# A change to a kernel

A Trainium2 kernel in raw Bass. Each change is traced through the code before it is run; then its result is given, and at the end why.

## The inputs

From the reference program:

~~~python
D_MODEL = 1024
BATCH = 1
SEQ = 256
DEPTH = 1
GRID_W = 64
CTX_LEN = 256
FNET_DIM = 512
FNET_GROUPS = 4
FNET_GROUP_DIM = FNET_DIM // FNET_GROUPS
HG_DIM = 512
HG_HEADS = 4
HG_HEAD_DIM = HG_DIM // HG_HEADS
HG_CHUNK = 16
D_FF = 2816
CONV_K = 3
N_MOD = 6
EPS = 1e-6
OFF_FNET = 0
OFF_Q = OFF_FNET + FNET_DIM
OFF_FF = OFF_Q + HG_DIM
OFF_FB = OFF_FF + HG_DIM
OFF_I = OFF_FB + HG_DIM
OFF_G = OFF_I + HG_DIM
OFF_GA = OFF_G + HG_DIM
OFF_GB = OFF_GA + D_MODEL
IN_DIM = OFF_GB + D_MODEL
CHUNK = 64
N_PREV_CHUNKS = 8
BAND = N_PREV_CHUNKS + 1
D_MIX = D_MODEL
HEAD_DIM = 64
ATTN_WIDTH = D_MIX // 2
N_ATTN_HEADS = ATTN_WIDTH // HEAD_DIM
CONV_WIDTH = D_MIX // 4
POOL_WIDTH = D_MIX - ATTN_WIDTH - CONV_WIDTH
POOL_WINDOWS = (2, 4, 8, 16)
N_POOL_GROUPS = len(POOL_WINDOWS)
POOL_GROUP = POOL_WIDTH // N_POOL_GROUPS
REL_CLIP = 128
D_IN = 3 * ATTN_WIDTH + 3 * CONV_WIDTH + POOL_WIDTH
D_FF_2 = 4 * D_MODEL
NEG_INF = -1e30
_drawn_inputs = setup_inputs
def setup_inputs(seed=0):
    out = dict(first_inputs(seed))
    for name, value in second_inputs(seed + 1).items():
        if name != "x":
            out[name + "_2"] = value
    return out
def setup_inputs(seed=0):
    import zlib
    import numpy as np
    out = dict(_drawn_inputs(seed))
    spreads = {}
    factors = {'ctx': 8.0,
     'c_ctx': 8.0,
     'hg_lb': 8.0,
     'hg_onorm_g': 4.155,
     'ffn_conv_b': 7.899,
     'q_norm_g_2': 8.0,
     'k_norm_g_2': 8.0,
     'rel_bias_2': 6.403}
    for name, (base, spread) in spreads.items():
        noise = np.random.default_rng([zlib.crc32(name.encode()), seed]).standard_normal(out[name].shape)
        drawn = base * np.exp(spread * noise) if base else spread * noise
        out[name] = jnp.asarray(drawn.astype(out[name].dtype))
    for name, factor in factors.items():
        out[name] = (out[name] * factor).astype(out[name].dtype)
    return out
~~~

## The kernel

This version passes the check below. Parts that the changes do not touch are left out, as marked.

~~~python
import numpy as np
import concourse.bass as bass
from concourse import mybir
F32 = mybir.dt.float32
F32R = mybir.dt.float32r
U8 = mybir.dt.uint8
ALU = mybir.AluOpType
ACT = mybir.ActivationFunctionType
AX = mybir.AxisListType
P = 128
T = 256
D = 1024
KT = D // P
# ... lines 14 to 16 left out
EPS = 1e-6
LEVELS = [1, 2, 4, 8, 16, 32, 64]
# ... lines 19 to 26 left out
NV = _at
# ... lines 28 to 32 left out
NC = _at
class Queue:
    def __init__(self, sem):
        self.sem, self.count, self.ops, self.seen = sem, 0, [], {}
    def wait(self, *marks):
        for sem, value in marks:
            if self.seen.get(sem.name, 0) < value:
                self.seen[sem.name] = value
                self.ops.append(lambda e, s=sem, v=value: e.wait_ge(s, v))
    def do(self, fn):
        self.count += 1
        self.ops.append(lambda e, f=fn: f(e).then_inc(self.sem, 1))
        return self.sem, self.count
    def go(self, fn):
        self.ops.append(fn)
    def replay(self, e):
        for op in self.ops:
# ... lines 50 to 59 stand in the diff
        if 2 <= i < 10:
            plan += [("ada_hi", 2 * (i - 2), 2048), ("ada_hi", 2 * (i - 2) + 1, 2048)]
    for name, n in (("w_a", 2), ("w_b", 2), ("w_out", 4)):
        plan += [(name, i, 2048) for i in range(n)]
    for i in range(22):
        plan.append(("ffn_up", i, 2048))
        if i >= 5 and i % 2:
            plan.append(("ffn_down", (i - 5) // 2, 2048))
    plan += [("ffn_down", 9, 2048), ("ffn_down", 10, 2048)]
    for name, n in (("w_in_2", 10), ("w_out_2", 4)):
        plan += [(name, i, 2048) for i in range(n)]
    for i in range(16):
        plan.append(("w_mlp1", i, 2048))
        if i >= 2:
            plan.append(("w_mlp2", i - 2, 2048))
    return plan + [("w_mlp2", 14, 2048), ("w_mlp2", 15, 2048)]
def build(nc, io):
# ... lines 77 to 81 left out
    PE, SC, VE, PO, SY = (Queue(sem(n)) for n in ("pe_done", "act_done", "dve_done", "pool_done", "sp_done"))
# ... lines 83 to 86 left out
    def keep(name, shape, dt=F32):
        size = int(np.prod(shape[1:])) * (1 if dt == U8 else 4)
        t = place(name, shape, dt, cursor[0])
        cursor[0] += (size + 31) // 32 * 32
        return t
# ... lines 92 to 94 left out
    XR = keep("XR", [P, KT, T])
    con = keep("con", [P, NC])
    masks = keep("masks", [P, len(LEVELS), P], U8)
    vec = keep("vec", [P, NV])
    CB = keep("CB", [P, D])
    RC = keep("RC", [P, 64])
    ones = keep("ones", [P, T])
    eps = keep("eps", [P, 1])
    C2 = keep("C2", [P, KT, 2])
    MOD = keep("MOD", [P, 16, 2])
    warmed = keep("warmed", [P, 1])
    A1 = keep("A1", [P, KT, 2])
    MODX = keep("MODX", [P, 32])
    A2 = keep("A2", [P, KT])
    LBE = keep("LBE", [P, 8])
    LBM = keep("LBM", [P, 4])
    LB = keep("LB", [P, 4])
    LB1 = keep("LB1", [P, 4])
# ... lines 113 to 118 stand in the diff
    def v(name, i=0, n=None):
        a, w = VEC[name]
        return vec[:, a + i:a + i + (w if n is None else n)]
    def c(name):
        a, w = CON[name]
        return con[:, a:a + w]
    ident = c("ident")
    bank = [nc.alloc_psum_tensor(f"bank{i}", [P, 512], F32) for i in range(8)]
    freed = {i: [] for i in range(8)}
    ring = {"g": [0, 1, 2], "m": [3, 4, 5, 6, 7]}
    turn = {"g": 0, "m": 0}
    def claim(b):
        PE.wait(*freed[b])
        freed[b] = []
        return b
    def take(kind):
        turn[kind] += 1
        return claim(ring[kind][turn[kind] % len(ring[kind])])
    def load(eng, name, dst, src):
        s = sem(f"in_{name}")
        eng.go(lambda e: e.dma_start(dst, src).then_inc(s, 16))
        return s, 16
    CX = area("CX", [P, KT, T], 32)
    MASKF = area("MASKF", [P, len(LEVELS), P], 40)
# ... lines 143 to 158 stand in the diff
        order[(name, i)] = n
    slot_of = {}
    nsplit = [0]
    issued = [0]
    prepped = [0]
    def issue_loads(upto):
        while issued[0] < min(upto, len(plan)):
            n = issued[0]
            name, i, cols = plan[n]
            s = n % NRAW
            if n >= NRAW:
                SY.wait(*raw_free[n - NRAW])
            SY.go(lambda e, s=s, name=name, i=i, cols=cols:
                  e.dma_start(raw[s][:, 0:cols], io[name][i]).then_inc(s_raw[s], 16))
            n_raw[s] += 16
            arrived[n] = (s_raw[s], n_raw[s])
            issued[0] += 1
    def lo_engine(name, i):
        return PO if name in ("w_in", "w_a", "w_b", "w_out", "ffn_up", "ffn_down", "w_in_2", "w_out_2") else VE
    def prep(n):
        name, i, cols = plan[n]
        r = raw[n % NRAW]
        if name == "ada_hi":
            VE.wait(arrived[n], c_rows[0])
            for j in range(2):
                f = 2 * i + j
                m = VE.do(lambda e, j=j, f=f: e.tensor_tensor_reduce(
                    out=r[:, j * D:(j + 1) * D], in0=r[:, j * D:(j + 1) * D], in1=CB[:, :], scale=1.0, scalar=0.0,
                    op0=ALU.mult, op1=ALU.add, accum_out=MODX[:, f:f + 1]))
            side_done[i] = m
            raw_free[n] = [m]
            issue_loads(n + NRAW + 1)
            return
        s = nsplit[0] % NHI
        nsplit[0] += 1
        slot_of[n] = s
        h, l = whi[s], wlo[s]
        prev = hi_free.get(s, [])
        SC.wait(arrived[n], *prev)
# ... lines 198 to 206 stand in the diff
            prep(prepped[0])
            prepped[0] += 1
    side_done = {}
    def chunk(name, i):
        n = order[(name, i)]
        look, more = n, NHI - 1
        while more and look + 1 < len(plan):
# ... lines 214 to 220 stand in the diff
        hi_free[s] = [mark]
    def mm3(out, h, l, col, xh, xl, first, last):
        PE.go(lambda e: e.matmul(out, h[:, col:col + P], xh, start=first, stop=False, skip_group_check=True))
        PE.go(lambda e: e.matmul(out, h[:, col:col + P], xl, start=False, stop=False, skip_group_check=True))
        op = lambda e: e.matmul(out, l[:, col:col + P], xh, start=False, stop=last, skip_group_check=True)
        return PE.do(op) if last else PE.go(op)
    m_ones = PO.do(lambda e: e.memset(ones[:, :], 1.0))
    m_eps = PO.do(lambda e: e.memset(eps[:, :], EPS))
    one128 = ones[:, 0:P]
    issue_loads(NRAW)
    HN = area("HN", [P, 2, KT, T], 72)
    H1h = area("H1h", [P, 2, KT, T], 0, F32R)
# ... lines 233 to 244 stand in the diff
    def rstd_columns(b, n, width, at, after):
        SC.wait(after)
        m = SC.do(lambda e: e.activation(RC[:, at:at + n], bank[b][:, 0:n], ACT.Sqrt, bias=eps[:, 0:1],
                                         scale=1.0 / width))
# ... lines 249 to 258 stand in the diff
        return RC[:, i:i + 1].to_broadcast([P, P])
# ... lines 260 to 362 stand in the diff
    F = area("F", [P, 2, 2, NH, T], 32)
    K = area("K", [P, 2, 2, NH, T], 48)
    VT = area("VT", [P, 2, NH, T], 64)
    f_ready = {0: [], 1: []}
    vt_ready = []
# ... lines 368 to 388 left out
    MGh = area("MGh", [P, KT, T], 0, F32R)
    MGl = area("MGl", [P, KT, T], 16, F32R)
    kk, kc = {}, []
    def both_inputs(i):
        s, h, l = chunk("w_in", i)
        for j in range(2):
            b = take("g")
            for k in range(KT):
                PE.wait(his[1][k], h1[1][k])
                m = mm3(bank[b][:, :].rearrange("p (x t) -> p x t", x=2), h, l, (j * KT + k) * P,
                        H1h[:, :, k, :], H1l[:, :, k, :], k == 0, k == KT - 1)
            if j == 1:
                chunk_done(s, m)
# ... lines 402 to 408 stand in the diff
            else:
                a = SC.do(lambda e, src=src, d=d, head=head: e.activation(F[:, :, d, head, :], src, ACT.Sigmoid))
                VE.wait(a, lb_ready)
                f_ready[d].append(VE.do(lambda e, d=d, head=head: e.tensor_scalar(
                    F[:, :, d, head, :], F[:, :, d, head, :], LB1[:, head:head + 1], LB[:, head:head + 1],
                    ALU.mult, ALU.add)))
            freed[b].append(a)
        return m
    def ctx_decay():
        PO.wait(*h1_all)
        m_xs = [PO.do(lambda e: e.memset(XS[:, 0, :, T - 1:T], 1.0)),
                PO.do(lambda e: e.memset(XS[:, 1, :, 0:1], 1.0))]
        for x in (1, 0):
            for d in range(2):
                VE.wait(f_ready[d][-1])
                kk[x, d] = VE.do(lambda e, x=x, d=d: e.tensor_scalar(K[:, x, d, :, :], F[:, x, d, :, :], -1.0, 1.0,
                                                                     ALU.mult, ALU.add))
# ... lines 426 to 437 left out
    def evict(b, m, out, func=ACT.Copy, after=()):
        SC.wait(m, *after)
# ... lines 440 to 446 left out
    def transposes(srcs, outs, after, before):
        PE.wait(*after)
        done = []
# ... lines 450 to 486 left out
        marks["ks"] = VE.do(lambda e: e.tensor_tensor(KS[:, :, :], K[:, 0, 0, :, :], K[:, 0, 1, :, :], ALU.add))
    def diagonal():
        PE.wait(marks["ks"], *marks["q"])
        marks["a"] = []
        for t in range(2):
            b = take("m")
            cols = slice(t * P, (t + 1) * P)
# ... lines 494 to 505 left out
    def level(li):
# ... lines 507 to 510 left out
        for t in range(2):
            b = take("m")
            cols = slice(t * P, (t + 1) * P)
# ... lines 514 to 550 left out
    def level_wide():
        PE.wait(*marks["qf"], *marks["kf"])
        marks["aw"] = []
        for d in range(2):
            b = take("m")
            ks, ts = (slice(0, P), slice(P, T)) if d == 0 else (slice(P, T), slice(0, P))
# ... lines 557 to 617 left out
    def fourier_1():
        PE.wait(*marks["fu"])
        marks["t1"] = []
        for t in range(2):
            for gp in range(2):
# ... lines 623 to 627 left out
                marks["t1"].append(evict(b, m, flat(T1[:, t, 2 * gp:2 * gp + 2, :]),
                                         after=[marks["state_pe"]]))
# ... lines 630 to 649 left out
    for i in range(20):
        if 2 <= i < 8:
            m = h1c_done = both_inputs(i)
        else:
            s, h, l = chunk("w_in", i)
            b = take("g")
            for k in range(KT):
                PE.wait(his[0][k], h1[0][k])
# ... lines 658 to 670 left out
        elif i < 12:
            marks["sg"] = evict(b, m, flat(SG[:, 2 * (i - 10):2 * (i - 10) + 2, :]), ACT.Silu,
                                after=[marks["state_pe"]])
# ... lines 674 to 719 left out
    def gated(b, m, g, ready, f):
        VE.wait(m, ready)
# ... lines 722 to 731 left out
    mg = {}
    for i in range(2):
        for jp, (b, m) in enumerate(quad("w_b", i, YHh, YHl)):
# ... lines 735 to 737 left out
            s = VE.do(lambda e, f=f: e.tensor_tensor(GA[:, f:f + 2, :], GA[:, f:f + 2, :], GB[:, f:f + 2, :],
                                                     ALU.add))
            SC.wait(s, hx_done)
            a = SC.do(lambda e, f=f: e.activation(MGh[:, f:f + 2, :], GA[:, f:f + 2, :], ACT.Copy))
            VE.wait(a)
            y = VE.do(lambda e, f=f: e.tensor_tensor(MGl[:, f:f + 2, :], GA[:, f:f + 2, :],
                                                     MGh[:, f:f + 2, :].bitcast(F32), ALU.subtract))
            mg[f] = mg[f + 1] = [a, y]
    mod_ready = {}
    def mods(a, n):
        prep_upto(max(order[("ada_hi", i)] for i in range(a // 2, (a + n) // 2)))
        VE.wait(side_done[(a + n) // 2 - 1])
        mod_ready[a] = VE.do(lambda e: e.tensor_tensor(MODX[:, a:a + n], MODX[:, a:a + n], v("ada_b", 16 + a, n),
# ... lines 751 to 782 stand in the diff
        hs = []
        for k in range(KT + 1):
            if k < KT:
                t = VE.do(lambda e, k=k: e.scalar_tensor_tensor(tmp[:, k, :], XR[:, k, :], gain[:, k:k + 1],
                                                                bank[b][:, 0:T], ALU.mult, ALU.mult))
                SC.wait(t)
                if shift is None:
                    hs.append(SC.do(lambda e, k=k: e.activation(xh[:, k, :], tmp[:, k, :], ACT.Copy)))
                else:
                    hs.append(SC.do(lambda e, k=k: e.activation(xh[:, k, :], tmp[:, k, :], ACT.Identity,
                                                                bias=shift[:, k:k + 1])))
                if k == KT - 1:
                    freed[b].append(t)
            if k and shift is None:
                PO.wait(hs[k - 1])
                out.append([hs[k - 1], PO.do(lambda e, k=k - 1: e.tensor_tensor(
                    xl[:, k, :], tmp[:, k, :], xh[:, k, :].bitcast(F32), ALU.subtract))])
            elif k:
                VE.wait(hs[k - 1])
# ... lines 802 to 834 stand in the diff
    SY.wait(merge_done)
    bias_in = load(SY, "bias", BI[:, :, :], io["bias"])
    pw_in = load(SY, "pool_w", PW[:, :, :], io["pool_w"])
    NA = 8
    AH = area("AH", [P, NA, T], 0, F32R)
# ... lines 840 to 842 left out
    AT = [area(f"AT{i}", [P, T], 62 + i) for i in range(2)]
# ... lines 844 to 846 left out
    acc = [claim(b) for b in (4, 5, 6, 7)]
# ... lines 848 to 859 left out
    def convolve(i):
# ... lines 861 to 863 left out
        prev = [mid, mid]
        for dr, dc in taps:
            for s in range(2):
# ... lines 867 to 871 left out
                VE.wait(prev[s])
# ... lines 873 to 876 left out
    def gate(i):
        SC.wait(conv_done[i][0])
        silu_done[i] = SC.do(lambda e: e.activation(SI[i % 2][:, :], Y[i % 4][:, 0, :], ACT.Silu))
    def gated_high(i):
        at = AT[i % 2]
# ... lines 882 to 884 left out
        SC.wait(m, merge_done, *a_read.get(i - NA, []))
        ah_done[i] = SC.do(lambda e: e.activation(AH[:, i % NA, :], at[:, :], ACT.Copy))
    def gated_low(i):
        at = AT[i % 2]
        VE.wait(ah_done[i], *a_read.get(i - NA, []))
        a_done[i] = [ah_done[i], VE.do(lambda e: e.tensor_tensor(
            AL[:, i % NA, :], at[:, :], AH[:, i % NA, :].bitcast(F32), ALU.subtract))]
    def contract(name, j, xh, xl, slots, ready, last, tell):
        s, h, l = chunk(name, j)
        ends = last == 2 * j + 1
        blocks_ = [(kk_, f) for kk_ in range(2) for f in range(KT)]
        if ends:
            blocks_ = [(kk_, f) for fp in range(4) for kk_ in range(2) for f in (2 * fp, 2 * fp + 1)]
        for n, (kk_, f) in enumerate(blocks_):
            k = 2 * j + kk_
            PE.wait(*ready[k])
            m = mm3(bank[acc[f // 2]][:, f % 2 * T:(f % 2 + 1) * T], h, l, (kk_ * KT + f) * P,
                    xh[:, k % slots, :], xl[:, k % slots, :], k == 0 and f % 2 == 0, ends and n % 4 == 3 or n == 15)
            if ends and n % 4 == 3:
                tell(n // 4, m)
        chunk_done(s, m)
        return m
    def down(j):
# ... lines 908 to 924 stand in the diff
        if i >= 2:
            gated_high(i - 2)
        if i < 22:
            convolve(i)
        if i >= 2:
            gated_low(i - 2)
        if 1 <= i < 23:
            gate(i - 1)
        if i == 22:
            warm(ACT.Sqrt)
# ... lines 935 to 947 stand in the diff
    t = SC.do(lambda e: e.activation(RC[:, 0:4], RC[:, 0:4], ACT.Sqrt))
    VE.wait(t)
    r12 = VE.do(lambda e: e.reciprocal(RC[:, 0:4], RC[:, 0:4]))
    b2 = take("m")
    rs2 = rows(b2, [wide(2), wide(3)], r12)
    b1 = take("m")
    rs1 = rows(b1, [wide(0), wide(1)], r12)
# ... lines 955 to 960 left out
    for f in range(KT):
        x = VE.do(lambda e, f=f: e.scalar_tensor_tensor(XR[:, f, :], XR[:, f, :], v("final_g", f, 1),
                                                        bank[b1][:, 0:T], ALU.mult, ALU.mult))
    freed[b1].append(x)
# ... lines 965 to 972 left out
    MXh = area("MXh", [P, KT, T], 40, F32R)
    MXl = area("MXl", [P, KT, T], 48, F32R)
# ... lines 975 to 984 left out
    def qk_columns(i):
        PE.wait(qk_sq[i], con_in)
# ... lines 987 to 995 left out
    def qk_norm(i):
        b = take("m")
        at = 16 + 8 * i
        PE.wait(qk_rc[i], con_in)
        for n in range(8):
            half = slice(64 * (n % 2), 64 * (n % 2) + 64)
            col = RC[:, at + n:at + n + 1].to_broadcast([P, 64])
# ... lines 1003 to 1010 left out
    S = [S0, S1]
    probs = {}
    def scores(g):
# ... lines 1014 to 1016 left out
        ready = []
# ... lines 1018 to 1034 left out
        VE.wait(*ready)
# ... lines 1036 to 1039 left out
        for t in range(2):
            for n in range(4 * g, 4 * g + 4):
                ex = SC.do(lambda e, t=t, n=n, g=g: e.activation(
                    S[t][:, n, :], S[t][:, n, :], ACT.Exp, bias=MX[:, 8 * t + n:8 * t + n + 1],
                    accum_out=SM[:, 8 * g + 4 * t + n % 4:8 * g + 4 * t + n % 4 + 1]))
        probs[g] = ex
    def probabilities(g):
        VE.wait(probs[g])
        rc = VE.do(lambda e: e.reciprocal(SM[:, 8 * g:8 * g + 8], SM[:, 8 * g:8 * g + 8]))
        VE.wait(rc)
        probs["n", g] = [VE.do(lambda e, t=t: e.tensor_tensor(
            S[t][:, 4 * g:4 * g + 4, :], S[t][:, 4 * g:4 * g + 4, :],
            SM[:, 8 * g + 4 * t:8 * g + 4 * t + 4].unsqueeze(2).to_broadcast([P, 4, P * (t + 1)]), ALU.mult))
            for t in range(2)]
# ... lines 1054 to 1070 left out
        for n, (f, src, w) in enumerate(groups):
# ... lines 1072 to 1078 left out
    def pool_product():
        PE.wait(pool_m["m"], pw_in)
        b = take("m")
        for f in range(2):
            m = PE.do(lambda e, f=f: e.matmul(bank[b][:, f * T:(f + 1) * T], PW[:, f, :], PM[:, f, :], start=True,
                                              stop=True))
        VE.wait(m)
        for f in range(2):
            y = VE.do(lambda e, f=f: e.tensor_scalar(UP[:, f, :], bank[b][:, f * T:(f + 1) * T],
                                                     v("pool_scale", f, 1), None, ALU.mult))
        freed[b].append(y)
        mix[6] = mix[7] = to_mix(UP[:, :, :], 6, 2, y)
# ... lines 1091 to 1108 left out
    def to_mix(src, k, n, after):
        SC.wait(after, *h3[-1])
        a = SC.do(lambda e: e.activation(MXh[:, k:k + n, :], src, ACT.Copy))
        VE.wait(a)
        return [a, VE.do(lambda e: e.tensor_tensor(MXl[:, k:k + n, :], src, MXh[:, k:k + n, :].bitcast(F32),
                                                   ALU.subtract))]
    for i in range(10):
        b, m = pair_when("w_in_2", i, H3h, H3l, h3)
        pp[i] = evict(b, m, flat(PP[:, 2 * i:2 * i + 2, :]), after=[down_done])
        if i < 4:
            SC.wait(pp[i], *([qk_cols[i - 2]] if i >= 2 else []))
            qk_sq[i] = SC.do(lambda e, i=i: e.activation(SQq[i % 2][:, :, :], PP[:, 2 * i:2 * i + 2, :], ACT.Square))
        if 2 <= i < 6:
            qk_norm(i - 2)
        if 1 <= i < 5:
            qk_columns(i - 1)
        if i == 6:
            srcs = [[PP[:, 8 + n, t * P:(t + 1) * P] for n in range(4)] for t in range(2)]
            vv = transposes(srcs, [flat(VV[:, t, :, :]) for t in range(2)], [pp[4], pp[5]], [down_done, x])
# ... lines 1128 to 1141 stand in the diff
        b = take("m")
        for j in range(2):
            for par in range(2):
                h = 2 * (2 * tp + j) + par
                n = HORDER.index(h)
                o = bank[b][64 * par:64 * par + 64, j * T:(j + 1) * T]
                w = [VV[:, t, h // 2, 64 * par:64 * par + 64] for t in range(2)]
                PE.go(lambda e, o=o, w=w, n=n: e.matmul(o[:, 0:P], w[0], PT[:, 0, n, :], start=True, stop=True))
                PE.go(lambda e, o=o, w=w, n=n: e.matmul(o[:, P:T], w[0], PT[:, 1, n, :], start=True, stop=False))
                m = PE.do(lambda e, o=o, w=w, n=n: e.matmul(o[:, P:T], w[1], PT[:, 2, n, :], start=False, stop=True))
        src = bank[b][:, :].rearrange("p (a t) -> p a t", a=2)
        mix[2 * tp] = mix[2 * tp + 1] = to_mix(src, 2 * tp, 2, m)
        freed[b].append(mix[2 * tp][1])
    SQ3 = area("SQ3", [P, KT, T], 72)
    TMP3 = area("TMP3", [P, KT, T], 0)
# ... lines 1157 to 1174 stand in the diff
    FL = area("FL", [P, NF, T], 32, F32R)
    FR = [area(f"FR{i}", [P, 2, T], 88 + 2 * i) for i in range(2)]
    FQ = [area(f"FQ{i}", [P, 2, T], 92 + 2 * i) for i in range(2)]
    f_done, f_read = {}, {}
    fr_free = [[], []]
    ring["m"] = [3]
    acc = [claim(b) for b in (4, 5, 6, 7)]
    s_out = sem("stores")
    def mlp_out(i, m):
        x = add_to_x(acc[i], m, 2 * i, None)
        SY.wait(x)
        SY.go(lambda e: e.dma_start(io["out"][:, 2 * i:2 * i + 2, :], XR[:, 2 * i:2 * i + 2, :]).then_inc(s_out, 16))
    def mlp_up(i):
        b, m = pair_when("w_mlp1", i, H4h, H4l, h4)
        fr, fq = FR[i % 2], FQ[i % 2]
        at = 2 * i % NF
# ... lines 1191 to 1195 left out
        SC.wait(q, out2_done, *f_read.get(i - NF // 2, []))
# ... lines 1197 to 1207 left out
    SY.wait((s_out, 64))
# ... lines 1209 to 1214 left out
def tiles(w, ft, order=None):
    k, n = w.shape
    b = w.reshape(k // P, P, n // P, P).transpose(2, 1, 0, 3)
    if order is not None:
        b = b[order]
    if ft:
        b = b.reshape(-1, ft, P, k // P, P).transpose(0, 2, 1, 3, 4)
        return np.ascontiguousarray(b.reshape(b.shape[0], P, -1))
    b = b.transpose(2, 1, 0, 3).reshape(k // P // 2, 2, P, n // P, P).transpose(0, 2, 1, 3, 4)
    return np.ascontiguousarray(b.reshape(k // P // 2, P, -1))
def wide_rows(w):
    k, n = w.shape
    return np.ascontiguousarray(w.T.reshape(n // P // 2, 2, P, k).transpose(0, 2, 1, 3).reshape(-1, P, 2 * k))
# ... lines 1228 to 1230 left out
def constants():
    con = np.zeros((P, NC), np.float32)
# ... lines 1233 to 1242 left out
    both = np.stack([np.cos(ang) * s, -np.sin(ang) * s])
# ... lines 1244 to 1251 left out
    masks = np.zeros((P, len(LEVELS), P), np.float32)
# ... lines 1253 to 1263 left out
def kernel(**inputs):
# ... lines 1265 to 1267 left out
    con, masks = constants()
    dup = lambda a: np.concatenate([a.reshape(-1), a.reshape(-1)])[:, None]
    cols = {
# ... lines 1271 to 1273 left out
        "final_g": columns(g["final_g"]), "norm1_g_2": columns(g["norm1_g_2"]),
# ... lines 1275 to 1277 left out
        "c2": np.stack([g["c"].reshape(KT, P), g["c_ctx"].reshape(KT, P)], 2).transpose(1, 0, 2).reshape(P, -1),
    }
    pw = np.zeros((P, 2, P), np.float32)
# ... lines 1281 to 1283 left out
    w_in = g["w_in"][0]
    arrays = {
        "vec": np.ascontiguousarray(np.concatenate([cols[n] for n in VEC], 1)),
        "con": con, "masks": masks,
        "xT": np.ascontiguousarray(g["x"][0].T.reshape(KT, P, T).transpose(1, 0, 2)),
        "ctxT": np.ascontiguousarray(g["ctx"][0].T.reshape(KT, P, T).transpose(1, 0, 2)),
# ... lines 1290 to 1296 stand in the diff
        "ffn_up": tiles(g["ffn_up"][0], 2, [f for i in range(22) for f in (i, i + 22)]),
        "ffn_down": tiles(g["ffn_down"][0], 0),
        "w_in_2": tiles(g["w_in_2"][0], 2, [*range(12), 18, 19, *range(14, 18), 12, 13]), "w_out_2": tiles(g["w_out_2"][0], 2),
        "w_mlp1": tiles(g["w_mlp1_2"][0], 2), "w_mlp2": tiles(g["w_mlp2_2"][0], 0),
    }
    nc = bacc.Bacc("TRN2", target_bir_lowering=False, num_devices=1)
    io, feed = {}, {}
    for name, a in arrays.items():
        feed[f"in_{name}"] = a
        io[name] = nc.dram_tensor(f"in_{name}", a.shape, mybir.dt.from_np(a.dtype), kind="ExternalInput").ap()
    io["out"] = nc.dram_tensor("out_x", (P, KT, T), F32, kind="ExternalOutput").ap()
    build(nc, io)
    r = run(nc, [feed], core_ids=[0])
    got = r.results[0]["out_x"]
    return np.ascontiguousarray(got.transpose(2, 1, 0).reshape(1, T, D))
~~~

## The check

Each version is built for the chip and then run in the instruction-level simulator with its race detector on. The run must end, and the outputs must be finite and agree with the reference within bounds. A version can fail by a data race, a semaphore race, a deadlock, NaN or inf, wrong values, a read of memory that it has not written, or a refusal by the build. The simulator fills memory that was never written with NaN and refuses most reads of bytes that still belong to an earlier tile. The race detector takes semaphore waits and drains, with what follows from them, as order. Queue order serves between TensorE's matmuls and transposes, except in the row-tile case below; on another engine it does not order a compute instruction's write after an earlier compute instruction's read, whatever the distance. It also counts as data races, when nothing orders them, two engines on one PSUM bank and 32-partition quadrant, reads included; two matmuls from different row tiles of one tiling mode into one bank and quadrant; and two Pool instructions in which different Q7 cores both read or both write the same 16 partitions, the cores being counted from each operand's start partition. A wait on an engine's compute instruction covers its earlier compute instructions. Most reads of SBUF or PSUM bytes last written under another tensor's name are refused, padding included.

## Change 1, to the kernel above

~~~diff
--- before.py
+++ after.py
@@ -50,10 +50,9 @@
             op(e)
 def chunk_plan():
     plan = []
-    for i in range(4):
-        if i == 3:
-            plan.append(("w_in", 0, 2048))
-        plan += [("ada_s", i, 2048), ("ada_p", i, 2048)]
+    for name, i in (("ada_s", 0), ("ada_s", 1), ("ada_p", 0), ("ada_s", 2), ("ada_p", 1), ("ada_s", 3), ("ada_p", 2),
+                    ("ada_s", 4), ("w_in", 0)):
+        plan.append((name, i, 2048))
     for i in range(20):
         if i:
             plan.append(("w_in", i, 2048))
@@ -113,6 +112,7 @@
     MX = keep("MX", [P, 16])
     SM = keep("SM", [P, 16])
     GG = keep("GG", [P, KT])
+    G2 = keep("G2", [P, KT, 2])
     base = cursor[0]
     def area(name, shape, kb, dt=F32):
         return place(name, shape, dt, base + int(kb * 1024))
@@ -143,16 +143,15 @@
     CBX = area("CBX", [P, D], 44)
     c_in = [load(SC, "c", CB[:, :], io["c_row"].to_broadcast([P, D])),
             load(SC, "c_ctx", CBX[:, :], io["c_ctx_row"].to_broadcast([P, D]))]
-    vec_in = load(SC, "vec", vec[:, :], io["vec"])
+    vec_in = load(SY, "vec", vec[:, :], io["vec"])
     x_in = load(SC, "x", XR[:, :, :], io["xT"])
     ctx_in = load(SC, "ctx", CX[:, :, :], io["ctxT"])
-    con_in = load(SC, "con", con[:, :], io["con"])
-    masks_in = load(SC, "masks", MASKF[:, :, :], io["masks"])
+    ident_in = load(SC, "ident", ident, io["con"][:, 0:P])
     plan = chunk_plan()
     s_raw = [sem(f"raw{i}") for i in range(NRAW)]
     n_raw = [0] * NRAW
     arrived, raw_free = {}, {}
-    split_hi, split_lo = {}, {}
+    split = {}
     hi_free = {}
     order = {}
     for n, (name, i, cols) in enumerate(plan):
@@ -198,9 +197,15 @@
         a = SC.do(lambda e: e.activation(h[:, 0:cols], r[:, 0:cols], ACT.Copy))
         L = lo_engine(name, i)
         L.wait(arrived[n], a, *prev)
-        b = L.do(lambda e: e.tensor_tensor(l[:, 0:cols], r[:, 0:cols], h[:, 0:cols].bitcast(F32), ALU.subtract))
-        split_hi[n], split_lo[n] = a, b
-        raw_free[n] = [a, b]
+        half = cols // 2 if (name, i) == ("w_in", 0) else 0
+        b = [L.do(lambda e: e.tensor_tensor(l[:, half:cols], r[:, half:cols], h[:, half:cols].bitcast(F32),
+                                            ALU.subtract))]
+        if half:
+            VE.wait(a, *prev)
+            b.append(VE.do(lambda e: e.tensor_tensor(l[:, 0:half], r[:, 0:half], h[:, 0:half].bitcast(F32),
+                                                     ALU.subtract)))
+        split[n] = [a, *b]
+        raw_free[n] = split[n]
         issue_loads(n + NRAW + 1)
     def prep_upto(n):
         while prepped[0] <= min(n, len(plan) - 1):
@@ -214,7 +219,7 @@
             look += 1
             more -= plan[look][0] != "ada_hi"
         prep_upto(look)
-        PE.wait(split_hi[n], split_lo[n])
+        PE.wait(*split[n])
         s = slot_of[n]
         return s, whi[s], wlo[s]
     def chunk_done(s, mark):
@@ -233,12 +238,12 @@
     H1l = area("H1l", [P, 2, KT, T], 16, F32R)
     SPARE = [area(f"SPARE{i}", [P, D], 48 + 4 * i) for i in range(2)]
     c_rows = []
+    SC.wait(vec_in)
+    c2 = SC.do(lambda e: e.activation(C2[:, :, :], v("c2").rearrange("p (k j) -> p k j", j=2), ACT.Silu))
     SC.wait(c_in[0])
     c_rows.append(SC.do(lambda e: e.activation(CB[:, :], CB[:, :], ACT.Silu)))
     SC.wait(c_in[1])
     c_rows.append(SC.do(lambda e: e.activation(CBX[:, :], CBX[:, :], ACT.Silu)))
-    SC.wait(vec_in)
-    c2 = SC.do(lambda e: e.activation(C2[:, :, :], v("c2").rearrange("p (k j) -> p k j", j=2), ACT.Silu))
     def column(b, i, sq, first, last):
         op = lambda e: e.matmul(bank[b][:, i:i + 1], sq, ones[:, 0:1], start=first, stop=last, skip_group_check=True)
         return PE.do(op) if last else PE.go(op)
@@ -249,10 +254,10 @@
         freed[b].append(m)
         VE.wait(m)
         return VE.do(lambda e: e.reciprocal(RC[:, at:at + n], RC[:, at:at + n]))
-    def rows(b, cols, ready):
-        PE.wait(ready, con_in)
+    def rows(b, cols, ready, at=0):
+        PE.wait(ready, ident_in)
         for i, col in enumerate(cols):
-            op = lambda e, i=i, col=col: e.matmul(bank[b][:, i * P:(i + 1) * P], col, ident, start=True, stop=True)
+            op = lambda e, i=i, col=col: e.matmul(bank[b][:, (at + i) * P:(at + i + 1) * P], col, ident, start=True, stop=True)
             m = PE.do(op) if i == len(cols) - 1 else PE.go(op)
         return m
     def wide(i):
@@ -260,103 +265,120 @@
     lbr = v("hg_lb").rearrange("p (r h) -> p r h", r=2)
     LBE2 = LBE[:, :].rearrange("p (r h) -> p r h", r=2)
     VE.wait(vec_in)
-    m = VE.do(lambda e: e.tensor_tensor(LBM[:, :], lbr[:, 0, :], lbr[:, 1, :], ALU.max))
-    VE.wait(m)
-    m = VE.do(lambda e: e.tensor_tensor(LBE2, lbr, LBM[:, :].unsqueeze(1).to_broadcast([P, 2, 4]), ALU.subtract))
-    SC.wait(m)
-    lb_exp = SC.do(lambda e: e.activation(LBE[:, :], LBE[:, :], ACT.Exp))
-    hn, sums = [], []
-    for x, (src, src_in) in enumerate(((XR, x_in), (CX, ctx_in))):
-        SC.wait(src_in)
-        m = SC.do(lambda e, x=x, src=src: e.activation(HN[:, x, :, :], src[:, :, :], ACT.Square))
-        for n in (4, 2, 1):
-            PO.wait(m)
-            m = PO.do(lambda e, x=x, n=n: e.tensor_tensor(HN[:, x, 0:n, :], HN[:, x, 0:n, :], HN[:, x, n:2 * n, :],
-                                                         ALU.add))
-        sums.append(m)
-    def input_norm(x, src):
+    lb_max = VE.do(lambda e: e.tensor_tensor(LBM[:, :], lbr[:, 0, :], lbr[:, 1, :], ALU.max))
+    def warm(func):
+        SC.do(lambda e: e.activation(warmed[:, 0:1], eps[:, 0:1], func))
+    def input_columns(x):
         PE.wait(sums[x], m_ones)
-        SC.wait(m_eps)
         b = take("m")
         for t in range(2):
-            op = lambda e, t=t: e.matmul(bank[b][:, t:t + 1], HN[:, x, 0, t * P:(t + 1) * P], ones[:, 0:1],
-                                         start=t == 0, stop=True, skip_group_check=True)
-            m = PE.do(op)
-        rc = rstd_columns(b, 2, D, 2 * x, m)
-        br = take("m")
-        rs = rows(br, [wide(2 * x), wide(2 * x + 1)], rc)
-        VE.wait(rs)
-        hn.append(VE.do(lambda e: e.tensor_tensor(
-            HN[:, x, :, :], src[:, :, :], bank[br][:, 0:T].unsqueeze(1).to_broadcast([P, KT, T]), ALU.mult)))
-        freed[br].append(hn[-1])
-    PE.wait(c2)
-    VE.wait(*c_rows)
+            m = PE.do(lambda e, t=t: e.matmul(bank[b][:, t:t + 1], HN[:, x, 0, t * P:(t + 1) * P], ones[:, 0:1],
+                                              start=t == 0, stop=True, skip_group_check=True))
+        return rstd_columns(b, 2, D, 2 * x, m)
     bm = take("m")
-    modp = bank[bm][:, 0:16].rearrange("p (f j) -> p f j", j=2)
+    modp = bank[bm][:, 0:12].rearrange("p (f j) -> p f j", j=2)
     spare_free = [[], []]
-    for i in range(4):
+    ada_tiles = [8, 10, 12, 14, 0]
+    def ada_rows(i):
         n = order[("ada_s", i)]
         VE.wait(arrived[n])
         r = raw[n % NRAW]
         for f in range(2):
             VE.wait(*spare_free[f])
             for j, (row, out) in enumerate(((CB, SPARE[f][:, :]), (CBX, r[:, f * D:(f + 1) * D]))):
-                scale_done = VE.do(lambda e, r=r, f=f, j=j, i=i, row=row, out=out: e.tensor_tensor_reduce(
+                VE.wait(c_rows[j])
+                m = VE.do(lambda e, f=f, j=j, row=row, out=out: e.tensor_tensor_reduce(
                     out=out, in0=r[:, f * D:(f + 1) * D], in1=row[:, :], scale=1.0, scalar=0.0,
-                    op0=ALU.mult, op1=ALU.add, accum_out=MOD[:, 8 + 2 * i + f, j:j + 1]))
+                    op0=ALU.mult, op1=ALU.add, accum_out=MOD[:, ada_tiles[i] + f, j:j + 1]))
                 if j == 0:
-                    spare_free[f] = [scale_done]
-        raw_free[n] = [scale_done]
+                    spare_free[f] = [m]
+        raw_free[n] = [m]
         issue_loads(n + NRAW + 1)
+        return m
+    def ada_columns(i):
         n = order[("ada_p", i)]
-        PE.wait(arrived[n])
+        PE.wait(arrived[n], c2)
         r = raw[n % NRAW]
         for f in range(2):
             for k in range(KT):
-                op = lambda e, r=r, f=f, k=k, i=i: e.matmul(
+                op = lambda e, f=f, k=k: e.matmul(
                     modp[:, 2 * i + f, :], r[:, (f * KT + k) * P:(f * KT + k + 1) * P], C2[:, k, :],
                     start=k == 0, stop=k == KT - 1)
                 m = PE.do(op) if f == 1 and k == KT - 1 else PE.go(op)
         raw_free[n] = [m]
         issue_loads(n + NRAW + 1)
-        if i == 0:
-            VE.wait(lb_exp)
-            a = VE.do(lambda e: e.tensor_tensor(LBM[:, :], LBE2[:, 0, :], LBE2[:, 1, :], ALU.add))
-            VE.wait(a)
-            a = VE.do(lambda e: e.reciprocal(LBM[:, :], LBM[:, :]))
-            VE.wait(a)
-            a = VE.do(lambda e: e.tensor_tensor(LB[:, :], LBE2[:, 0, :], LBM[:, :], ALU.mult))
-            VE.wait(a)
-            lb_ready = VE.do(lambda e: e.tensor_scalar(LB1[:, :], LB[:, :], -1.0, 1.0, ALU.mult, ALU.add))
-        elif i == 1:
-            input_norm(0, XR)
-        elif i == 2:
-            input_norm(1, CX)
-            prep(order[("w_in", 0)])
+        return m
+    ada_rows(0)
+    ada_rows(1)
+    sums = []
+    for x, (src, src_in) in enumerate(((XR, x_in), (CX, ctx_in))):
+        SC.wait(src_in)
+        m = SC.do(lambda e, x=x, src=src: e.activation(HN[:, x, :, :], src[:, :, :], ACT.Square))
+        E = PO if x else VE
+        for n in (4, 2, 1):
+            E.wait(m)
+            m = E.do(lambda e, x=x, n=n: e.tensor_tensor(HN[:, x, 0:n, :], HN[:, x, 0:n, :], HN[:, x, n:2 * n, :],
+                                                         ALU.add))
+        sums.append(m)
+    ada_columns(0)
+    VE.wait(lb_max)
+    a = VE.do(lambda e: e.tensor_tensor(LBE2, lbr, LBM[:, :].unsqueeze(1).to_broadcast([P, 2, 4]), ALU.subtract))
+    SC.wait(a)
+    lb_exp = SC.do(lambda e: e.activation(LBE[:, :], LBE[:, :], ACT.Exp))
+    SC.wait(m_eps)
+    warm(ACT.Sqrt)
+    ada_rows(2)
+    rcs = [input_columns(0)]
+    ada_columns(1)
+    VE.wait(lb_exp)
+    a = VE.do(lambda e: e.tensor_tensor(LBM[:, :], LBE2[:, 0, :], LBE2[:, 1, :], ALU.add))
+    VE.wait(a)
+    a = VE.do(lambda e: e.reciprocal(LBM[:, :], LBM[:, :]))
+    VE.wait(a)
+    a = VE.do(lambda e: e.tensor_tensor(LB[:, :], LBE2[:, 0, :], LBM[:, :], ALU.mult))
+    VE.wait(a)
+    lb_ready = VE.do(lambda e: e.tensor_scalar(LB1[:, :], LB[:, :], -1.0, 1.0, ALU.mult, ALU.add))
+    ada_rows(3)
+    rcs.append(input_columns(1))
+    br = take("m")
+    rs = [rows(br, [wide(2 * x), wide(2 * x + 1)], rcs[x], 2 * x) for x in range(2)]
+    shifts = ada_columns(2)
+    scale_done = ada_rows(4)
+    prep(order[("w_in", 0)])
+    masks_in = load(SY, "masks", MASKF[:, :, :], io["masks"])
+    con_in = load(SY, "con", con[:, P:NC], io["con"][:, P:NC])
     prepped[0] = 9
     VE.wait(scale_done)
     both = lambda ap: ap.unsqueeze(2).to_broadcast([P, KT, 2])
     a = VE.do(lambda e: e.tensor_tensor(MOD[:, 8:16, :], MOD[:, 8:16, :], both(v("ada_b", 8, 8)), ALU.add))
+    a0 = VE.do(lambda e: e.tensor_tensor(MOD[:, 0:2, :], MOD[:, 0:2, :],
+                                         v("ada_b", 0, 2).unsqueeze(2).to_broadcast([P, 2, 2]), ALU.add))
     VE.wait(a)
     a1 = VE.do(lambda e: e.scalar_tensor_tensor(A1[:, :, :], MOD[:, 8:16, :], 1.0, both(v("norm1_g")), ALU.add,
                                                 ALU.mult))
-    VE.wait(m)
-    m = VE.do(lambda e: e.tensor_tensor(MOD[:, 0:8, :], modp, both(v("ada_b", 0, 8)), ALU.add))
+    VE.wait(shifts)
+    m = VE.do(lambda e: e.tensor_tensor(MOD[:, 2:8, :], modp, v("ada_b", 2, 6).unsqueeze(2).to_broadcast([P, 6, 2]),
+                                        ALU.add))
     freed[bm].append(m)
-    VE.wait(m, a1, *hn)
+    VE.wait(m, a0, a1, *rs)
     his, h1 = [[], []], [[], []]
     for x in range(2):
         for k in range(KT + 1):
             if k < KT:
-                m = VE.do(lambda e, k=k, x=x: e.tensor_scalar(HN[:, x, k, :], HN[:, x, k, :], A1[:, k, x:x + 1],
-                                                              MOD[:, k, x:x + 1], ALU.mult, ALU.add))
+                src = (XR, CX)[x]
+                m = VE.do(lambda e, k=k, x=x, src=src, br=br: e.scalar_tensor_tensor(
+                    HN[:, x, k, :], src[:, k, :], A1[:, k, x:x + 1], bank[br][:, x * T:(x + 1) * T], ALU.mult, ALU.mult))
                 SC.wait(m)
-                his[x].append(SC.do(lambda e, k=k, x=x: e.activation(H1h[:, x, k, :], HN[:, x, k, :], ACT.Copy)))
+                his[x].append(SC.do(lambda e, k=k, x=x: e.activation(H1h[:, x, k, :], HN[:, x, k, :], ACT.Identity,
+                                                                     bias=MOD[:, k, x:x + 1])))
+                if x == 0 and k in (3, 7):
+                    prep_upto(9 + k // 7)
             if k:
                 VE.wait(his[x][k - 1])
-                h1[x].append(VE.do(lambda e, k=k - 1, x=x: e.tensor_tensor(
-                    H1l[:, x, k, :], HN[:, x, k, :], H1h[:, x, k, :].bitcast(F32), ALU.subtract)))
-        prep_upto(9 + x)
+                h1[x].append(VE.do(lambda e, k=k - 1, x=x: e.scalar_tensor_tensor(
+                    H1l[:, x, k, :], HN[:, x, k, :], MOD[:, k, x:x + 1], H1h[:, x, k, :].bitcast(F32),
+                    ALU.add, ALU.subtract)))
+    freed[br].append(m)
     h1_all = [his[1][-1], h1[1][-1]]
     VE.wait(masks_in)
     m_masks = VE.do(lambda e: e.tensor_copy(masks[:, :, :], MASKF[:, :, :]))
@@ -402,7 +424,7 @@
             f = 2 * (i - 2) + j
             d, head = f // 4, f % 4
             src = bank[b][:, :].rearrange("p (x t) -> p x t", x=2)
-            SC.wait(m, *hn, m_masks, scale_done)
+            SC.wait(m, h1[1][-1], m_masks, scale_done)
             if d == 2:
                 a = SC.do(lambda e, src=src, head=head: e.activation(VT[:, :, head, :], src, ACT.Copy))
                 vt_ready.append(a)
@@ -751,32 +773,43 @@
                                                        ALU.add))
     mods(0, 32)
     VE.wait(mod_ready[0])
+    g2 = [VE.do(lambda e: e.tensor_copy(G2[:, :, 0], ones[:, 0:KT])),
+          VE.do(lambda e: e.tensor_tensor(G2[:, :, 1], v("final_g"), v("final_g"), ALU.mult))]
     gg = VE.do(lambda e: e.tensor_tensor(GG[:, :], v("final_g"), v("norm1_g_2"), ALU.mult))
     a2 = VE.do(lambda e: e.scalar_tensor_tensor(A2[:, :], MODX[:, 16:24], 1.0, v("norm2_g"), ALU.add, ALU.mult))
-    def add_to_x(b, m, f, gate):
-        VE.wait(m)
-        for j in range(2):
+    def add_to_x(b, ready, f, gate, js=(0, 1)):
+        VE.wait(ready)
+        for j in js:
             g = 1.0 if gate is None else MODX[:, gate + f + j:gate + f + j + 1]
             a = VE.do(lambda e, j=j, g=g: e.scalar_tensor_tensor(
                 XR[:, f + j, :], bank[b][:, j * T:(j + 1) * T], g, XR[:, f + j, :], ALU.mult, ALU.add))
         freed[b].append(a)
         return a
-    def squares(sq, f, after, gain=None):
+    def squares(sq, f, after, n=2):
         SC.wait(after)
-        if gain is None:
-            return SC.do(lambda e: e.activation(sq[:, f:f + 2, :], XR[:, f:f + 2, :], ACT.Square))
-        for k in (f, f + 1):
-            m = SC.do(lambda e, k=k: e.activation(sq[:, k, :], XR[:, k, :], ACT.Square, scale=gain[:, k:k + 1]))
+        return SC.do(lambda e: e.activation(sq[:, f:f + n, :], XR[:, f:f + n, :], ACT.Square))
+    def square_columns(b, sq, f, ready, n=2):
+        PE.wait(ready)
+        for k in range(f, f + n):
+            for t in range(2):
+                m = column(b, t, sq[:, k, t * P:(t + 1) * P], k + t == 0, k == KT - 1)
         return m
-    def square_columns(b, at, sq, f, ready, opens):
-        PE.wait(ready)
-        for k in (f, f + 1):
-            for t in range(2):
-                m = column(b, at + t, sq[:, k, t * P:(t + 1) * P], opens and k == 0 and t == 0,
-                           k == KT - 1 and t == 1)
-        return m
-    def warm(func):
-        SC.do(lambda e: e.activation(warmed[:, 0:1], eps[:, 0:1], func))
+    def project(name, xh, xl, ready, ks, gate, sq):
+        bs = take("m")
+        warm(ACT.Sqrt)
+        prev = None
+        for i in range(3):
+            b, m = pair_when(name, i, xh, xl, ready, ks)
+            now = squares(sq, 2 * i, add_to_x(b, m, 2 * i, gate))
+            if i:
+                square_columns(bs, sq, 2 * i - 2, prev)
+            prev = now
+        ends = pair_when(name, 3, xh, xl, ready, ks, True)
+        parts = [squares(sq, 6 + j, add_to_x(b, m, 6, gate, (j,)), 1) for j, (b, m) in enumerate(ends)]
+        square_columns(bs, sq, 4, prev)
+        for j in range(2):
+            done = square_columns(bs, sq, 6 + j, parts[j], 1)
+        return bs, done, ends[1][1]
     def normed(rs, b, gain, shift, tmp, xh, xl):
         out = []
         VE.wait(rs)
@@ -802,33 +835,28 @@
                 out.append([hs[k - 1], VE.do(lambda e, k=k - 1: e.scalar_tensor_tensor(
                     xl[:, k, :], tmp[:, k, :], shift[:, k:k + 1], xh[:, k, :].bitcast(F32), ALU.add, ALU.subtract))])
         return out
-    def pair_when(name, i, xh, xl, ready, ks=range(KT)):
+    def pair_when(name, i, xh, xl, ready, ks=range(KT), apart=False):
         s, h, l = chunk(name, i)
-        b = take("g")
-        for n, k in enumerate(ks):
+        bs = [take("g"), take("g")] if apart else [take("g")] * 2
+        todo = [(n, k, j) for j in range(2) for n, k in enumerate(ks)] if apart else [
+            (n, k, j) for n, k in enumerate(ks) for j in range(2)]
+        marks_ = []
+        for n, k, j in todo:
             PE.wait(*ready[k])
-            for j in range(2):
-                m = mm3(bank[b][:, j * T:(j + 1) * T], h, l, (j * KT + k) * P, xh[:, k, :], xl[:, k, :],
-                        n + j == 0, n == KT - 1)
+            m = mm3(bank[bs[j]][:, j * T:(j + 1) * T], h, l, (j * KT + k) * P, xh[:, k, :], xl[:, k, :],
+                    n == 0 and (j == 0 or apart), n == KT - 1)
+            if n == KT - 1:
+                marks_.append((bs[j], m))
         chunk_done(s, m)
-        return b, m
+        return marks_ if apart else (bs[0], m)
     SQ1 = area("SQ1", [P, KT, T], 48)
     TMP1 = area("TMP1", [P, KT, T], 40)
     H2h = area("H2h", [P, KT, T], 24, F32R)
     H2l = area("H2l", [P, KT, T], 32, F32R)
-    bs = take("m")
-    warm(ACT.Sqrt)
-    sq = {}
-    for i in range(4):
-        b, m = pair_when("w_out", i, MGh, MGl, mg)
-        sq[i] = squares(SQ1, 2 * i, add_to_x(b, m, 2 * i, 0))
-        if i:
-            square_columns(bs, 0, SQ1, 2 * i - 2, sq[i - 1], i == 1)
-    merge_done = m
-    m = square_columns(bs, 0, SQ1, 6, sq[3], False)
+    bs, m, merge_done = project("w_out", MGh, MGl, mg, range(KT), 0, SQ1)
     rc = rstd_columns(bs, 2, D, 0, m)
     warm(ACT.Silu)
-    br = take("m")
+    br = claim(3)
     h2 = normed(rows(br, [wide(0), wide(1)], rc), br, A2, MODX[:, 8:16], TMP1, H2h, H2l)
     BI = area("BI", [P, 8, 384], 72)
     PW = area("PW", [P, 2, P], 96)
@@ -908,17 +936,23 @@
         m = contract("ffn_down", j, AH, AL, NA, a_done, 21, residual)
         a_read[2 * j] = a_read[2 * j + 1] = [m]
     SQ2 = area("SQ2", [P, KT, T], 48)
-    SQG = area("SQG", [P, KT, T], 84)
-    bs = take("m")
+    rb = 3
     sqs = {}
     def residual(i, m):
-        a = add_to_x(acc[i], m, 2 * i, 24)
-        sqs[i] = [squares(SQ2, 2 * i, a), squares(SQG, 2 * i, a, v("final_g"))]
-        if i:
-            residual_columns(i - 1)
+        sqs[i] = squares(SQ2, 2 * i, add_to_x(acc[i], m, 2 * i, 24))
+        if i == 0:
+            claim(rb)
+        if i >= 2:
+            residual_columns(i - 2)
     def residual_columns(i):
-        square_columns(bs, 0, SQ2, 2 * i, sqs[i][0], i == 0)
-        return square_columns(bs, 2, SQG, 2 * i, sqs[i][1], False)
+        PE.wait(sqs[i], *g2)
+        for k in (2 * i, 2 * i + 1):
+            for t in range(2):
+                op = lambda e, k=k, t=t: e.matmul(
+                    bank[rb][:, 2 * t:2 * t + 2], SQ2[:, k, t * P:(t + 1) * P], G2[:, k, :],
+                    start=k == 0 and t == 0, stop=k == KT - 1, skip_group_check=True)
+                m = PE.do(op) if (k, t) == (KT - 1, 1) else PE.go(op)
+        return m
     for i in range(24):
         if i < 22:
             up(i)
@@ -935,13 +969,14 @@
         if i >= 5 and i % 2:
             down((i - 5) // 2)
     down(10)
+    residual_columns(2)
     m = residual_columns(3)
     down_done = m
     ring["m"] = [3, 4, 5, 6, 7]
     VE.wait(m)
-    t = [VE.do(lambda e: e.tensor_scalar(RC[:, 0:2], bank[bs][:, 0:2], 1.0 / D, EPS, ALU.mult, ALU.add)),
-         VE.do(lambda e: e.tensor_scalar(RC[:, 2:4], bank[bs][:, 2:4], 1.0 / D, None, ALU.mult))]
-    freed[bs] += t
+    t = [VE.do(lambda e: e.tensor_scalar(RC[:, 0:2], bank[rb][:, 0:4:2], 1.0 / D, EPS, ALU.mult, ALU.add)),
+         VE.do(lambda e: e.tensor_scalar(RC[:, 2:4], bank[rb][:, 1:4:2], 1.0 / D, None, ALU.mult))]
+    freed[rb] += t
     VE.wait(*t)
     t = VE.do(lambda e: e.scalar_tensor_tensor(RC[:, 2:4], RC[:, 0:2], EPS, RC[:, 2:4], ALU.mult, ALU.add))
     SC.wait(t)
@@ -1128,14 +1163,14 @@
             scores(0)
         if i == 7:
             scores(1)
+            probabilities(0)
             pooling()
-            probabilities(0)
+            probabilities(1)
         if i == 8:
-            pool_product()
             turn_probabilities(0)
             short_conv()
-            probabilities(1)
     turn_probabilities(1)
+    pool_product()
     short_conv_gate()
     PE.wait(*probs["t", 0], *probs["t", 1], *vv)
     for tp in range(2):
@@ -1157,18 +1192,9 @@
     H4h = area("H4h", [P, KT, T], 8, F32R)
     H4l = area("H4l", [P, KT, T], 16, F32R)
     ready = [mix[k] for k in range(KT)]
-    bs = take("m")
-    warm(ACT.Sqrt)
-    sq = {}
-    for i in range(4):
-        b, m = pair_when("w_out_2", i, MXh, MXl, ready, [6, 7, 4, 5, 0, 1, 2, 3])
-        sq[i] = squares(SQ3, 2 * i, add_to_x(b, m, 2 * i, None))
-        if i:
-            square_columns(bs, 0, SQ3, 2 * i - 2, sq[i - 1], i == 1)
-    out2_done = m
-    m = square_columns(bs, 0, SQ3, 6, sq[3], False)
+    bs, m, out2_done = project("w_out_2", MXh, MXl, ready, [6, 7, 4, 5, 0, 1, 2, 3], None, SQ3)
     rc = rstd_columns(bs, 2, D, 0, m)
-    br = take("m")
+    br = claim(3)
     h4 = normed(rows(br, [wide(0), wide(1)], rc), br, v("norm2_g_2"), None, TMP3, H4h, H4l)
     NF = 8
     FH = area("FH", [P, NF, T], 24, F32R)
@@ -1290,7 +1316,8 @@
         "c_row": np.ascontiguousarray(g["c"].reshape(1, D)),
         "bias": bias_rows(g["rel_bias_2"][0]), "pool_w": pw,
         "c_ctx_row": np.ascontiguousarray(g["c_ctx"].reshape(1, D)),
-        "ada_p": tiles(g["ada_w"][0][:, :1024], 2), "ada_s": wide_rows(g["ada_w"][0][:, 1024:2048]),
+        "ada_p": tiles(g["ada_w"][0][:, 256:1024], 2),
+        "ada_s": wide_rows(np.concatenate([g["ada_w"][0][:, 1024:2048], g["ada_w"][0][:, 0:256]], 1)),
         "ada_hi": wide_rows(g["ada_w"][0][:, 2048:]),
         "w_in": tiles(w_in, 2, [*range(4, 20), *range(0, 4), *range(20, 40)]),
         "w_a": tiles(g["w_a"][0], 4), "w_b": tiles(g["w_b"][0], 4), "w_out": tiles(g["w_out"][0], 2),
~~~

### Trace

1. The diff, hunk by hunk.
- `chunk_plan`: nine opening entries s0, s1, p0, s2, p1, s3, p2, s4, w_in 0.
- `G2`: a new keep of 64 B.
- Loads: `vec` moves to SY. `con` becomes `ident_in` for columns 0:P on SC and `con_in` for P:NC on SY. `masks` moves to SY.
- `prep`: the low half of w_in 0 is split between PO and VE, and `split[n]` replaces two maps.
- `rows`: waits `ident_in` in place of `con_in` and takes an offset `at`.
- Opening: `ada_rows`, `ada_columns` and `input_columns`; one shared bank `br`; the norm is fused into A1 and the shift into SC and VE.
- `both_inputs`: waits `h1[1][-1]`.
- `project`, `pair_when(apart)` and `claim(3)` for `br`.
- Residual sums through `G2` in bank 3.
- `pool_product` is later; `probabilities` is reordered.
- Host arrays `ada_p` and `ada_s` are re-cut.

2. Plan and raw slots. Consumption runs `ada_rows(0)`, `ada_rows(1)`, `ada_columns(0)`, rows 2, columns 1, rows 3, columns 2, rows 4, `prep(w_in 0)`, which is plan order 0..8. Each ends in `issue_loads(n + NRAW + 1)` after setting `raw_free[n]`, so no key is missing. `prepped[0] = 9` matches nine entries. At x=0, k=3 calls `prep_upto(9)` (w_in 1) and k=7 calls `prep_upto(10)` (w_in 2).

3. Host shapes. Columns 256:1024 hold 6 tiles, so 3 `ada_p` chunks; 1024:2048 plus 0:256 hold 10 tiles, so 5 `ada_s` chunks. `ada_tiles = [8, 10, 12, 14, 0]` puts the last in MOD 0:2. `modp` is 12 columns for MOD 2:8, biased by `v("ada_b", 2, 6)`. The numbers agree.

4. Opening banks. `turn["m"]` starts at 0. Program order of takes is `bm` (ring index 1, bank 4), columns x=0 (5), columns x=1 (6), `br` (7). `rows` writes 0:256 for x=0 and 256:512 for x=1; VE reads only after `VE.wait(m, a0, a1, *rs)`, so PE and VE do not meet in bank 7. Each row matmul is complete in itself, so a later start clearing bits loses nothing. `freed[br].append(m)` takes the m of x=1, k=7, since `prep_upto` does not rebind it.

5. Fused norm. VE writes HN[x,k] as src·A1·rstd, SC adds `bias=MOD[:, k, x:x + 1]` into H1h, and VE computes (HN + MOD) − H1h. One PSUM input and a [P,1] pointer are legal. Can VE overwrite HN[0,0] while PE reads it? `rs` comes after the column matmuls on PE and closes that. The PO sums for x=1 reach VE through `sums[1]`, PE and `rs[1]`.

6. F overwriting the ctx area. F spans 32..48 KiB, over CX, MASKF and CBX. The SC wait holds `h1[1][-1]`, later on VE than every CX read; `m_masks` covers MASKF and `scale_done` covers CBX. It holds.

7. w_in 0 split. half = 1024: PO writes `l[:, 1024:2048]`, VE writes `l[:, 0:1024]`, both wait `a`, and PE waits `*split[n]` with all three marks. VE waited `arrived` only through `a`, whose engine waited it. Sound.

8. Constants: who waits for con columns P:NC? The only semaphore for them is `in_con`, raised by `load(SY, "con", con[:, P:NC], ...)`. Formerly the first `rows` call carried `PE.wait(ready, con_in)`, ordering all later PE reads of con. Now it carries `ident_in`, a different DMA of columns 0:P. The remaining printed waits on `con_in` are in `qk_columns` and `qk_norm`, in the second layer.
 Is con read earlier by PE? `constants()` builds `both = np.stack([np.cos(ang) * s, -np.sin(ang) * s])`, the Fourier matrices. `fourier_1` runs in the first layer, opens with `PE.wait(*marks["fu"])`, and its products go to T1. The matmul lines are left out, but they multiply by the transform, and con is the only printed home for it.

9. Can another chain cover that read? VE waits `masks_in`, issued just before con on SY, but it is a separate semaphore. Later raw loads on SY have their own semaphores. The Trainium skill's DMA page states that completion is not FIFO per issuing engine and that only the full increment, not a partial count, says that all data has landed. So likely neither helps. The diff adds no `con_in` wait. A left-out line of `fourier_1` could hold one, but its printed opening wait does not. This is an unordered DMA write and matmul read of con.

10. `project`. `bs` is taken from the m ring; `pair_when` for i=3 takes two g banks, with start at n == 0 for each j. `add_to_x(..., (j,))` reads half j of its own bank after its own mark, so the other bank's matmuls do not collide. Squares of tiles 6 and 7 feed columns with stop at k=7. `claim(3)` after `rstd_columns` waits `freed[3]`, even if `bs` were bank 3.

11. Residual sums. At i=0, `claim(rb)` waits h2's last read of bank 3. Only k=0, t=0 starts; columns 2:4 then find clear bits and overwrite, per the skill's PSUM page, and later k accumulate. Output column 2t is the plain sum and 2t+1 the gained one, matching `0:4:2` and `1:4:2`. `residual_columns` 0 and 1 run at i=2 and 3, then 2 and 3 after `down(10)`; `PE.wait(sqs[i], *g2)` orders G2. No cycle: sqs[0] needs only an earlier PE mark.

12. `pool_product` now follows both `turn_probabilities` calls. Does anything there overwrite PM or UP? Their areas are left out. `mix[6]` is still set before `ready` is formed.

13. Weighing. The arithmetic, bank use and chunk order hold. The one fault that follows from printed lines is the lost con order: `rows` shed `con_in` while the Fourier matmuls relied on it. Values would probably still be right because the DMA lands long before, yet the detector goes by order, not by timing. The forecast is a data race on con, with doubt left by the unseen Fourier lines.

Verdict before the run: it fails with a data race (chance of passing: 35 in 100).

### Result

The version passed the check.

## Why change 1 passed

A near version failed with a data race:

~~~text
RaceCondition: Single-core race (core 0)
READ(eps_66) without proper synchronization with prior op WRITE(eps_66) which is Pool instruction #6, but this READ is only synchronized with Pool instructions through #4.
Prior Instruction I-2886 :  PL Memset out=[dt.float32@eps_66_set:[[1, 128], [1, 1]]] mode=Const constant=897988541  update:S[pool_done]++1
Current Instruction I-560 : ACT Activation out=[dt.float32@warmed_69_set:[[1, 128], [1, 1]]] in=[dt.float32@eps_66_set:[[1, 128], [1, 1]], 0, 1, 0] func=ActivationFunctionType.Sqrt  update:S[act_done]++1
~~~

From that version to this one (the hunks that bear on the fault; 10 others are left out):

~~~diff
--- before.py
+++ after.py
@@ -269,20 +269,11 @@
     def warm(func):
         SC.do(lambda e: e.activation(warmed[:, 0:1], eps[:, 0:1], func))
-    hn = []
-    def input_norm(x, src):
+    def input_columns(x):
         PE.wait(sums[x], m_ones)
-        SC.wait(m_eps)
         b = take("m")
         for t in range(2):
-            op = lambda e, t=t: e.matmul(bank[b][:, t:t + 1], HN[:, x, 0, t * P:(t + 1) * P], ones[:, 0:1],
-                                         start=t == 0, stop=True, skip_group_check=True)
-            m = PE.do(op)
-        rc = rstd_columns(b, 2, D, 2 * x, m)
-        br = take("m")
-        rs = rows(br, [wide(2 * x), wide(2 * x + 1)], rc)
-        VE.wait(rs)
-        hn.append(VE.do(lambda e: e.tensor_tensor(
-            HN[:, x, :, :], src[:, :, :], bank[br][:, 0:T].unsqueeze(1).to_broadcast([P, KT, T]), ALU.mult)))
-        freed[br].append(hn[-1])
+            m = PE.do(lambda e, t=t: e.matmul(bank[b][:, t:t + 1], HN[:, x, 0, t * P:(t + 1) * P], ones[:, 0:1],
+                                              start=t == 0, stop=True, skip_group_check=True))
+        return rstd_columns(b, 2, D, 2 * x, m)
     bm = take("m")
     modp = bank[bm][:, 0:12].rearrange("p (f j) -> p f j", j=2)
@@ -335,7 +326,8 @@
     SC.wait(a)
     lb_exp = SC.do(lambda e: e.activation(LBE[:, :], LBE[:, :], ACT.Exp))
+    SC.wait(m_eps)
     warm(ACT.Sqrt)
     ada_rows(2)
-    input_norm(0, XR)
+    rcs = [input_columns(0)]
     ada_columns(1)
     VE.wait(lb_exp)
~~~

The easiest place to break is the first ScalarE read of `eps`. Change 1 moves `warm` to the opening, where `warm(ACT.Sqrt)` reads `eps[:, 0:1]`, which Pool writes by `m_eps = PO.do(...)`. Here `SC.wait(m_eps)` stands directly before that call, so the memset's increment orders the read.

In the near version this wait stood inside `input_norm`, called after `warm(ACT.Sqrt)` and `ada_rows(2)`. The message names that pair: Pool memset of `eps_66` (I-2886) against the ACT Sqrt into `warmed_69` (I-560), synchronized with Pool only through #4 while the memset is #6. No printed earlier ScalarE wait brings in the memset: the squares wait for loads, and `SC.wait(a)` waits for VectorE, whose x=0 sums no longer involve Pool. Deleting `input_norm` and putting the wait ahead of `warm` is what differs for this pair.

In the kernel before the change, `input_norm` ran `SC.wait(m_eps)` before `rstd_columns` first read `eps`, and the printed `warm` calls came much later. The rule is in the code and the message: a read on another engine needs a wait covering the write. The architecture page likewise says that engines synchronize only through semaphores.

On a chip. No chip run of this version is shown, and a pass in the simulator leaves that open.

The trace in hindsight. Steps 9 and 13 went wrong. Step 8 showed that `rows` now waits `ident_in`, and step 9 then took it that the Fourier matmuls read con unordered. The operands and waits of those matmuls were not seen, and step 9 itself allowed that a wait could be there. The clean run shows that no con read was left unordered, so the passing version lacks this fault. The printed `PE.wait(qk_sq[i], con_in)` and `PE.wait(qk_rc[i], con_in)` already showed readers naming `con_in` themselves although `rows` had waited for it earlier.

No step visited the moved read in `warm(ACT.Sqrt)`. Steps 4 and 5 treated the opening without asking who writes `eps`. The pair `SC.wait(m_eps)` and `warm(ACT.Sqrt)` is printed in the diff and closes it. The bank numbers 4, 5, 6 and 7, the nine plan entries and the 64 bytes of `G2` recount correctly.

To carry over. When a helper that reads a constant tile is called earlier than before, find the first read of that tile on its engine and check that the wait for the memset is queued ahead of it. When a wait is narrowed to part of a tensor, count a race only once a reader of the rest is seen without its own wait and no other chain covers that read.
